# A change to a kernel

A Trainium2 kernel in raw Bass. Each change is traced through the code before it is run; then its result is given, and at the end why.

## The inputs

From the reference program:

~~~python
D_MODEL = 2048
BATCH = 1
SEQ = 512
DEPTH = 1
CHUNK = 64
MEM_LEN = 256
H_A = 16
HKV_A = 2
G_A = H_A // HKV_A
HD_A = 64
WINDOW = 128
W_CH = WINDOW // CHUNK
H_B = 16
HD_B = 64
QBLK = 128
H_C = 4
HD_C = 256
NUM_BUCKETS = 32
MAX_DISTANCE = 128
A_Q = H_A * HD_A
A_KV = HKV_A * HD_A
B_W = H_B * HD_B
C_W = H_C * HD_C
N_BRANCH = 3
BRANCH_W = 1024
LN_EPS = 1e-5
SPLIT_SIZES = (A_Q, A_KV, A_KV, A_Q,
               B_W, B_W, B_W, H_B, B_W,
               C_W, C_W,
               N_BRANCH * D_MODEL)
N_IN = sum(SPLIT_SIZES)
kernel_name = "hybrid_swa_sink_fox_memxattn_deepnorm"
_drawn_inputs = setup_inputs
def setup_inputs(seed: int = 0) -> dict:
    key = jax.random.key(seed)
    ks = jax.random.split(key, 16)
    beta = (8.0 * DEPTH) ** -0.25
    f32 = jnp.float32
    x = jax.random.normal(ks[0], (BATCH, SEQ, D_MODEL), f32)
    mem = jax.random.normal(ks[1], (BATCH, MEM_LEN, D_MODEL), f32)
    ln_in_g = 1.0 + 0.02 * jax.random.normal(ks[2], (D_MODEL,), f32)
    ln_in_b = 0.02 * jax.random.normal(ks[3], (D_MODEL,), f32)
    rel_table = 0.5 * jax.random.normal(ks[4], (NUM_BUCKETS, H_A), f32)
    col_scale = jnp.concatenate([
        jnp.ones((A_Q + A_KV,), f32), jnp.full((A_KV,), beta, f32), jnp.ones((A_Q + 2 * B_W,), f32),
        jnp.full((B_W,), beta, f32), jnp.ones((H_B + B_W + 2 * C_W + N_BRANCH * D_MODEL,), f32)])
    w_in = jax.random.normal(ks[5], (DEPTH, D_MODEL, N_IN), f32) * (D_MODEL ** -0.5) * col_scale
    b_gate = 0.02 * jax.random.normal(ks[6], (DEPTH, N_BRANCH, D_MODEL), f32)
    b_forget = jnp.linspace(1.0, 6.0, H_B, dtype=f32)[None, :] + 0.1 * jax.random.normal(ks[7], (DEPTH, H_B), f32)
    sinks = 0.5 * jax.random.normal(ks[8], (DEPTH, H_A), f32)
    mkv_scale = jnp.concatenate([jnp.ones((C_W,), f32), jnp.full((C_W,), beta, f32)])
    w_mem_kv = jax.random.normal(ks[9], (DEPTH, D_MODEL, 2 * C_W), f32) * (D_MODEL ** -0.5) * mkv_scale
    w_branch = jax.random.normal(ks[10], (DEPTH, N_BRANCH, BRANCH_W, D_MODEL), f32) * (BRANCH_W ** -0.5) * beta
    w_out = jax.random.normal(ks[11], (DEPTH, D_MODEL, D_MODEL), f32) * (D_MODEL ** -0.5) * beta
    ln_g = 1.0 + 0.02 * jax.random.normal(ks[12], (DEPTH, D_MODEL), f32)
    ln_b = 0.02 * jax.random.normal(ks[13], (DEPTH, D_MODEL), f32)
    return {"x": x, "mem": mem, "ln_in_g": ln_in_g, "ln_in_b": ln_in_b, "rel_table": rel_table,
            "w_in": w_in, "b_gate": b_gate, "b_forget": b_forget, "sinks": sinks,
            "w_mem_kv": w_mem_kv, "w_branch": w_branch, "w_out": w_out, "ln_g": ln_g, "ln_b": ln_b}
def setup_inputs(seed=0):
    import zlib
    import numpy as np
    out = dict(_drawn_inputs(seed))
    spreads = {}
    factors = {'mem': 8.0,
     'ln_in_g': 2.772,
     'ln_in_b': 2.939,
     'rel_table': 8.0,
     'b_gate': 8.0,
     'b_forget': 147.072,
     'sinks': 200.0,
     'w_mem_kv': 8.0,
     'ln_g': 24.551,
     'ln_b': 23.453}
    for name, (base, spread) in spreads.items():
        noise = np.random.default_rng([zlib.crc32(name.encode()), seed]).standard_normal(out[name].shape)
        drawn = base * np.exp(spread * noise) if base else spread * noise
        out[name] = __import__('jax').numpy.asarray(drawn.astype(out[name].dtype))
    for name, factor in factors.items():
        out[name] = (out[name] * factor).astype(out[name].dtype)
    return out
~~~

## The kernel

This version passes the check below. Parts that the changes do not touch are left out, as marked.

~~~python
from contextlib import ExitStack
import concourse.bass as bass
from concourse import mybir
F32 = mybir.dt.float32
F32R = mybir.dt.float32r
BF16 = mybir.dt.bfloat16
ALU = mybir.AluOpType
ACT = mybir.ActivationFunctionType
AX = mybir.AxisListType
P = 128
D = 2048
SEQ = 512
# ... lines 13 to 63 left out
PRODUCTS = 7
G1, G5, G6, G2, G7, G3, G4 = range(PRODUCTS)
# ... lines 66 to 73 left out
DOUBLES = BT // 2
OUT_RING = 4
OUT_ORDER = (G1, G3, G5, G2, G6, G7, G4)
OUT_SEQ = [[(p, d) for p in OUT_ORDER for d in range(DOUBLES)] for g in range(OUT_GROUPS)]
OUT_SEQ[0][0:2 * DOUBLES] = [(p, d) for p in (G1, G3) for d in range(3)] + [(G1, 3), (G3, 3)]
OUT_POS = [{pd: n for n, pd in enumerate(seq)} for seq in OUT_SEQ]
def double(g, p, d):
    return PRODUCTS * DOUBLES * g + OUT_POS[g][p, d]
OUT_BASE = PIECES * GROUPS
LEFT_ORDER = [(p, d) for d in range(3) for p in (G5, G3)] + [(G1, d) for d in range(4)]
LEFT_ORDER += [(G3, 3), (G5, 3)] + [(p, d) for p in (G2, G6, G7) for d in range(4)]
# ... lines 85 to 103 left out
def program(nc, x, mem, ln_in_g, ln_in_b, rel_table, w_in, b_gate, b_forget, sinks,
# ... lines 105 to 248 left out
    def left_tiles(p, d):
# ... lines 250 to 253 left out
        first = 4 * d + (2 if p in (G2, G4) else 0)
        tok = {G1: slice(0, HALF), G7: slice(HALF, SEQ), G2: slice(0, SEQ), G4: slice(HALF, SEQ)}[p]
# ... lines 256 to 258 left out
    with ExitStack() as ctx:
# ... lines 260 to 379 left out
        m_summed = sem("merged_sums_ready")
        o_sum = {p: [sem(f"out_weight_sum{n}_{h}_ready") for h in range(2)] for n, p in ((1, G5), (2, G6))}
        o_sum[G7] = [sem("out_weight_sum3_ready")] * 2
# ... lines 383 to 393 left out
        def _(sp):
# ... lines 395 to 435 left out
            def load_group(g):
# ... lines 437 to 443 left out
                for n in range(chunks - RING, chunks):
                    d = n % RING
                    if not first:
                        sp.wait_ge(pc_lo, piece(g - 1, G7, 2 * d + 1) + 1)
# ... lines 448 to 496 left out
            for d in range(DOUBLES):
                load_out("11", w_x, 0, 0, 0, d)
            sp.wait_ge(multiplied, CH_OUT)
            for d in range(DOUBLES):
                load_out("22", w_y, 0, 1, 1, d)
            for d in range(DOUBLES):
                load_out("21", w_z, 0, 1, 0, d)
            sp.wait_ge(o_sum[G4][0], 16 * DOUBLES)
            for d in range(DOUBLES):
                split_done(0, G6, d)
                load_out("11", w_x, 1, 0, 0, d)
            for d in range(DOUBLES):
                split_done(0, G7, d)
                load_out("22", w_y, 1, 1, 1, d)
            for d in range(DOUBLES):
# ... lines 512 to 521 left out
            sp.wait_ge(t_ready, t_index(GROUPS, 1, 2 * DOUBLES))
# ... lines 523 to 532 left out
        def _(pe):
# ... lines 534 to 539 left out
            def chunk(c, per, i, job, jper, part, parts, hi, lo, width, between=None):
# ... lines 541 to 544 left out
                for kk in range(CK):
# ... lines 546 to 549 left out
                    if between and kk in between:
                        between[kk]()
# ... lines 552 to 585 left out
            def mem_chunk(n, between=None):
# ... lines 587 to 600 left out
                for kk in range(2):
# ... lines 602 to 614 left out
                    if between and kk in between:
                        between[kk]()
# ... lines 617 to 691 left out
            left = {G1: h_part(h_both, 0, first_half), G2: h_part(h_both, BT, first_half),
                    G4: h_part(h_both, BT, second_half), G7: h_part(h_both, 0, second_half)}
            for p, n in ((G5, S1), (G6, S2), (G3, S4)):
                left[p] = [h_sum[:, n, v, :, :] for v in range(2)]
            def gate_product(g, p, banks, first, stop, between=None):
                hi, lo = left[p]
                for k in range(BT):
# ... lines 699 to 710 left out
                    if between and k in between:
                        between[k]()
            def gate_group(g):
# ... lines 714 to 734 left out
                gate_product(g, G2, x, True, True)
# ... lines 736 to 738 left out
                gate_product(g, G7, z, False, False)
# ... lines 740 to 752 left out
            def b_pass(i, last_pair=False):
# ... lines 754 to 757 left out
                        pe.wait_ge(cum_loaded, 64 + 64 * i)
                        pe.wait_ge(gated, BT + i)
                    else:
                        pe.wait_ge(b_exp, 4 + 8 * i)
                    blocks = ((1, 1, 0), (0, 0, 0), (2, 0, P), (3, 2, 0))
                    for qb, b, col in blocks:
                        diag = col + qb * P
                        pe.matmul(sc[b][:, diag:diag + P], ident_b[:, :], causal[:, :], start=qb != 2,
                                  stop=False, skip_group_check=True)
                    for qb, b, col in blocks:
                        w = (qb + 1) * P
                        rng = slice(qb * P, (qb + 1) * P)
                        pe.matmul(sc[b][:, col:col + w], b_q1[:, hh, rng], b_k1[:, hh, 0:w],
                                  start=False, stop=False, skip_group_check=True)
                        last = pe.matmul(sc[b][:, col:col + w], b_q2[:, hh, rng], b_k2[:, hh, 0:w],
                                         start=False, stop=True, skip_group_check=True)
                        if qb != 0:
                            last.then_inc(b_scores, 1)
                def b_turn_stage(hh, key_blocks):
                    pe.wait_ge(b_probs, hh + 1 + 2 * i)
                    for kb in key_blocks:
                        fill(FILL_B + 4 * hh + kb, i, 8,
                             [((qb - kb) * P, b_p[:, q_off(qb) + kb * P:q_off(qb) + (kb + 1) * P])
                              for qb in range(kb, TT)])
                def b_values_stage(hh):
                    pe.wait_ge(copied, FILL_B + 4 * hh + 4 + 8 * i)
                    if hh == 0:
                        pe.wait_ge(v_ready, 1 + i)
                        if not last_pair:
                            pe.wait_ge(k_ready, 2 + i)
                    for kb in range(TT):
                        for part in (b_pth, b_ptl):
                            last = pe.matmul((ob, sc[2])[hh][:, kb * P:SEQ],
                                             b_v[:, kb, hh, :, :].rearrange("p x d -> p (x d)"),
                                             part[:, k_off(kb):k_off(kb + 1)],
                                             start=kb == 0 and part is b_pth,
                                             stop=kb == TT - 1 and part is b_ptl)
                    last.then_inc(b_o, 1)
                hooks = {0: {5: lambda: b_scores_stage(0)},
# ... lines 797 to 803 stand in the diff
                for s in range(4):
                    chunk(CH_P + s, 4, i, JOB_P + s // 2, 2, s % 2, 2, h_hi, h_lo, SEQ, hooks[s])
            pe.wait_ge(a21_loaded, 32)
            pe.wait_ge(ev_c12, 2 * KV_GROUPS + 2)
            chunk(CH_B, 0, 0, JOB_B, 0, 0, 2, h_hi, h_lo, SEQ)
            pe.wait_ge(ev_c11, 2 * KV_GROUPS)
            pe.wait_ge(ev_c21, 2 * KV_GROUPS + 2)
            chunk(CH_B + 1, 0, 0, JOB_B, 0, 1, 2, h_hi, h_lo, SEQ, {5: lambda: b_turn_k(1)})
            pe.wait_ge(made, 1)
            with pe.Fori(0, PAIRS - 1) as i:
                b_pass(i)
            b_pass(PAIRS - 1, True)
            def a_turn_v():
                pe.wait_ge(vt_ready, 1)
                fill(FILL_KV, 0, 0, [(t * P, a_vt[:, t * P:(t + 1) * P]) for t in range(TT)])
            for s in range(2):
                chunk(CH_AV + s, 0, 0, JOB_AV, 0, s, 2, h_hi, h_lo, SEQ)
            score_banks = ((sc[0], sc[1]), (sc[2], ob))
            def a_scores_stage(i, g):
                pe.wait_ge(k_ready, PAIRS + 1)
                pe.wait_ge(q_ready, 2 * HC + PAIRS + 1 + i)
                pe.wait_ge(gated, 2 * BT + i)
                for t in range(TT):
                    skip = 64 if t == 0 else 0
                    for hh in range(2):
                        half = slice(hh * 64, hh * 64 + 64)
                        last = pe.matmul(
                            score_banks[t // 2][hh][:, t % 2 * WIN + skip:(t % 2 + 1) * WIN],
                            a_q[half, t * P:(t + 1) * P],
                            a_k[half, g, t * P - 64 + skip:(t + 1) * P], start=True, stop=True)
                    if t % 2:
                        last.then_inc(a_scores, 1)
            def a_turn_stage(i, t):
                tiles = [(hh * P, a_p[:, t, hh, P:2 * P]) for hh in range(2)]
                if t:
                    tiles += [((4 + hh) * 64, a_p[:, t, hh, 0:P]) for hh in range(2)]
                pe.wait_ge(a_probs, t + 1 - 4 + 4 * i)
                fill(FILL_A + t - 4, i, 4, tiles)
            def a_values_stage(i, g):
# ... lines 843 to 916 left out
            def out_double(g, p, d, banks, first, tiles=(0, 1)):
                n = double(g, p, d)
                if g == 0:
                    pe.wait_ge(m_ready, LEFT_AT[G2 if p == G4 else p, d] + 1)
# ... lines 921 to 923 left out
                for j in range(2):
                    wh, wl = (o_ring[n % OUT_RING][:, v, j, :] for v in range(2))
                    for t in tiles:
# ... lines 927 to 931 left out
                        last = pe.matmul(banks[t][:, :], hi[:, j, tok], wh, start=False,
                                         stop=d == DOUBLES - 1 and j == 1, skip_group_check=True)
                if tiles[-1] == 1:
                    last.then_inc(pc_mult, 1)
                elif d == DOUBLES - 1:
                    last.then_inc(tile_done, 1)
            for g in range(OUT_GROUPS):
                z, x, y, w = out_pairs if g == 0 else out_pairs[1:] + out_pairs[0:1]
                banks = {G1: z, G3: x, G5: y, G2: w, G6: z, G7: w, G4: z}
                ev = 2 * (GROUPS + g)
                for p, d in OUT_SEQ[g]:
# ... lines 943 to 946 left out
                    if g == 0 and (p, d) == (G2, 0):
# ... lines 948 to 957 left out
                    if (p, d) == (G7, 0):
# ... lines 959 to 963 left out
                    out_double(g, p, d, banks[p], p in (G1, G3, G5, G2, G7))
# ... lines 965 to 967 left out
            for t in range(2):
                for d in range(DOUBLES):
                    out_double(OUT_GROUPS - 1, G4, d, banks[G4], False, (t,))
        @block.scalar
        def _(act):
# ... lines 973 to 1063 left out
            sources = {G1: w_11, G5: w_11, G6: w_11, G2: w_21, G7: w_12, G3: w_22, G4: w_21}
            loaded = {G1: "11", G2: "21", G3: "22"}
            summed = {G5: 1, G6: 2, G7: 3, G4: 4}
# ... lines 1067 to 1147 left out
            def gate_group(g):
                z, y, x = gate_banks(g)
                for p in range(PRODUCTS):
                    for k in range(BT):
# ... lines 1152 to 1169 left out
                        if k == 3 and p == G2:
                            act.wait_ge(pc_mult, piece(g, G2, 0))
# ... lines 1172 to 1278 left out
                        if not first:
                            a_parts(i)
                        job_done(CH_A + 1, 4, i)
                        act.activation(a_q[:, :], acc[JOB_A % 2][:, :], ACT.Copy, scale=0.125)\
                            .then_inc(q_ready, 1)
                        act.wait_ge(q_ready, 2 * HC + PAIRS + 1 + i)
                        act.sem_inc(acc_free[JOB_A % 2], 1)
                    if s == 3:
                        for t in range(TT):
                            first_key = P if t == 0 else 64
                            if t % 2 == 0:
                                act.wait_ge(a_negmax, t // 2 + 1 + 2 * i)
                                e = sink_exp[:, 2 * t:2 * t + 4]
                                act.activation(e, e, ACT.Exp).then_inc(a_exp, 1)
                            for hh in range(2):
                                c = 2 * t + hh
                                p = a_p[:, t, hh, first_key:2 * P]
                                act.activation(p, p, ACT.Exp, bias=neg_max[:, c:c + 1],
                                               accum_out=row_sum[:, c:c + 1]).then_inc(a_exp, 1)
                    split_hi(CH_A + s, 4, i)
                if at_end:
                    at_end()
                job_done(CH_A + 3, 4, i)
                act.wait_ge(gated, 2 * BT + i)
                tanh_half(JOB_A + 1, a_e[:, :])
            def first_pieces():
                piece_hi(KV_GROUPS, G1, 0)
                piece_hi(KV_GROUPS, G1, 1)
                a_probs_hi(PAIRS, (0, 1))
            a_pass(0, True)
            with act.Fori(1, PAIRS - 1) as i:
                a_pass(i, False)
            a_pass(PAIRS - 1, False, first_pieces)
            a_probs_hi(PAIRS, (2, 3))
            for g in range(KV_GROUPS, GROUPS):
                gate_group(g)
            for n in range(LOOKAHEAD):
                split_hi_now(CH_M + n)
            copy_c21(GROUPS - 1)
            def left_hi(p, d):
                if p == G1:
                    act.wait_ge(m_turned, 4 * d + 4)
                act.wait_ge(m_summed, d + 1 + (DOUBLES if p in (G2, G6, G7) else 0))
                hi, _, unsplit = left_tiles(p, d)
                act.activation(hi, unsplit, ACT.Copy).then_inc(m_hi_ready, 1)
            out_source = {G1: w_x, G5: w_x, G6: w_x, G3: w_y, G7: w_y, G2: w_z, G4: w_z}
            def double_hi(g, p, d):
                n = double(g, p, d)
                if p in (G1, G3, G2):
                    act.wait_ge(pc_loaded[{G1: "11", G3: "22", G2: "21"}[p]][d // 2], 32 * (GROUPS + g + 1))
                elif g and p in (G6, G4):
                    act.wait_ge(t_ready, t_index(GROUPS, 1, d) + (1 if p == G6 else 1 + DOUBLES))
                elif p in (G5, G6):
                    act.wait_ge(o_sum[p][d // 2], 32 * (g + 1))
                else:
                    act.wait_ge(o_sum[p][0], 16 * DOUBLES * (g + 1))
                if n >= OUT_RING:
                    act.wait_ge(pc_mult, OUT_BASE + n - OUT_RING + 1)
                act.activation(o_ring[n % OUT_RING][:, 0, :, :], out_source[p][:, 2 * d:2 * d + 2, :],
                               ACT.Copy).then_inc(pc_hi, 1)
            def turn_merged(nb, j):
                f = FILL_M + 4 * nb + j
                act.wait_ge(filled, f + 1)
                act.activation(merged[:, 4 * nb + j, :], tp[f % 2][:, :], ACT.Copy, scale=0.5)\
                    .then_inc(m_turned, 1)
                act.wait_ge(m_turned, 4 * nb + j + 1)
                act.sem_inc(copied, 1)
            last_m = N_BRANCH * (D // 512) - 1
            for m in range(last_m + 1):
                nb, p = m // N_BRANCH, m % N_BRANCH
                for s in range(4):
                    if nb and p == 0 and s >= 2:
                        turn_merged(nb - 1, 2 * s - 4)
                        turn_merged(nb - 1, 2 * s - 3)
                    split_hi(CH_M + 4 * m + s)
                    if nb == 0 and p < 2:
                        branch_hi(1 - p, 2 * s)
                        branch_hi(1 - p, 2 * s + 1)
                    if m == last_m - 1 and s:
                        left_hi(G5, s - 1)
                        left_hi(G3, s - 1)
                    if m == last_m and s == 0:
                        act.wait_ge(multiplied, CH_OUT - 4)
                        left_hi(G1, 0)
                        left_hi(G1, 1)
                    if m == last_m and s == 1:
                        double_hi(0, G1, 0)
                        double_hi(0, G1, 1)
                    if s == 2:
                        act.wait_ge(gate_biased, m + 1)
                        act.activation(gate[m % 2][:, :, :], gate[m % 2][:, :, :], ACT.Tanh, scale=0.5)\
                            .then_inc(gate_ready, 1)
            act.wait_ge(m_sum, 2 * TT * (D // 512 - 1) + TT)
            double_hi(0, G1, 2)
            job_done(CH_OUT - 1)
            left_hi(G1, 2)
            act.wait_ge(m_sum, 2 * TT * (D // 512))
            double_hi(0, G3, 0)
            turn_merged(D // 512 - 1, 0)
            turn_merged(D // 512 - 1, 1)
            double_hi(0, G3, 1)
            turn_merged(D // 512 - 1, 2)
# ... lines 1381 to 1392 stand in the diff
                        late.update({(G2, 2): (G6, 0), (G2, 3): (G6, 1), (G6, 0): (G6, 2), (G6, 1): (G6, 3)})
                        late.update({(G6, 2): (G7, 0), (G6, 3): (G7, 1), (G7, 0): (G7, 2), (G7, 1): (G7, 3)})
                        if (p, d) in late:
                            left_hi(*late[p, d])
                    z, x, y, w = out_pairs if g == 0 else out_pairs[1:] + out_pairs[0:1]
                    def copy_out(product, pair, buf, done, scale=1.0):
                        act.wait_ge(pc_mult, OUT_BASE + double(g, product, 3) + 1)
                        for t in range(2):
                            act.activation(buf[:, t, :], pair[t][:, :], ACT.Copy, scale=scale).then_inc(done, 1)
                    if (p, d) == (G2, 0):
                        if g:
                            act.wait_ge(st_c21, 16 * (GROUPS + 1))
                        copy_out(G1, z, o_s1, ev_s1)
                    if g and (p, d) == (G2, 1):
                        act.wait_ge(st_c12, 16 * (GROUPS + 1))
                        copy_out(G3, x, o_c12, ev_c12, -1.0)
                    if (p, d) == (G6, 0):
                        act.wait_ge(st_c22, 16 * (GROUPS + g))
                        copy_out(G5, y, o_v, ev_s5, -1.0 if g else 1.0)
                    if g and (p, d) == (G6, 3):
                        act.wait_ge(st_c11, 16 * (GROUPS + 2))
                        copy_out(G2, w, o_s1, ev_c11)
                    if g and (p, d) == (G7, 3):
                        act.wait_ge(st_c12, 16 * (GROUPS + 2))
                        copy_out(G6, z, o_c12, ev_u2, -1.0)
                    if g and (p, d) == (G4, 3):
                        act.wait_ge(st_c12, 16 * (GROUPS + 3))
                        act.wait_ge(st_c22, 16 * (GROUPS + 2))
                        copy_out(G7, w, o_v, ev_c22, -1.0)
                    if g and (p, d) == (G1, 1):
                        act.wait_ge(pc_mult, OUT_BASE + double(0, G7, 3) + 1)
                        act.wait_ge(ev_c22, 2 * GROUPS + 2)
                        act.wait_ge(st_c11, 16 * (GROUPS + 1))
                        for t in range(2):
                            act.activation(o_s1[:, t, :], out_pairs[3][t][:, :], ACT.Copy).then_inc(ev_s5, 1)
            for t in range(TT - 1):
                act.wait_ge(rstd_ready, TT + t + 1)
                act.wait_ge(centred, t + 1)
                act.activation(resid[:, t, :], resid[:, t, :], ACT.Copy, scale=small[:, 3, t:t + 1])\
# ... lines 1432 to 1435 left out
        def _(dve):
# ... lines 1437 to 1562 left out
            sources = {G1: w_11, G5: w_11, G6: w_11, G2: w_21, G7: w_12, G3: w_22, G4: w_21}
# ... lines 1564 to 1568 left out
            def weight_sum(g, t, k):
# ... lines 1570 to 1580 left out
                else:
                    dve.wait_ge(pc_lo, piece(g, G2, k) + 1)
# ... lines 1583 to 1708 left out
            for k in range(4):
                sums_in[G6, 2 * k + 1], sums_in[G2, 2 * k] = (3, k), (3, k + 4)
                sums_in[G7, 2 * k + 1], sums_in[G3, 2 * k] = (4, k), (4, k + 4)
# ... lines 1712 to 1716 left out
            def gate_group(g):
                table = first_sums if g in (0, KV_GROUPS) else sums_in
                z, y, x = gate_banks(g)
                for p in range(PRODUCTS):
                    for k in range(BT):
# ... lines 1722 to 1729 left out
                        if k == 5 and p == G3:
                            dve.wait_ge(pc_mult, piece(g, G7, 0))
# ... lines 1732 to 1766 left out
                last.then_inc(q_ready, 1)
                dve.wait_ge(q_ready, 2 * HC + count)
                dve.sem_inc(free, 1)
            def k_lo(count):
                dve.wait_ge(b_k_hi, 2 * count)
                for hh in range(2):
                    half, other = slice(hh * 64, hh * 64 + 64), slice(64 - hh * 64, P - hh * 64)
                    dve.tensor_tensor(b_k2[half, hh, :], ob[half, :], b_k1[half, hh, :].bitcast(F32), ALU.subtract)
                    last = dve.tensor_copy(b_k2[other, hh, :], b_k1[half, hh, :].bitcast(F32))
                last.then_inc(k_ready, 1)
            for s in range(2):
                split_lo(CH_B + s)
            k_lo(1)
            q_lo(1, acc[JOB_B % 2], acc_free[JOB_B % 2])
            def b_pass(i, last_pair=False):
                steps = Steps(dve, dve_sums, 3, i, base=7 * BT)
                def b_max(hh):
                    for n, (b, parts) in enumerate(((1, ((1, 0),)), (0, ((0, 0), (2, P))), (2, ((3, 0),)))):
                        dve.wait_ge(b_scores, 3 * hh + n + 1 + 6 * i)
                        for qb, col in parts:
                            last = dve.tensor_reduce(neg_max[:, 4 * hh + qb:4 * hh + qb + 1],
                                                     sc[b][:, col:col + (qb + 1) * P], AX.X, ALU.max,
                                                     negate=True)
                        last.then_inc(b_negmax, 1)
                def b_normalise(hh):
                    dve.wait_ge(b_exp, 4 * hh + 4 + 8 * i)
                    steps.mark(dve.reciprocal(row_inv[:, 4 * hh:4 * hh + 4], row_sum[:, 4 * hh:4 * hh + 4]))
                    steps.settle()
                    for qb in range(TT):
                        p = b_p[:, q_off(qb):q_off(qb + 1)]
                        last = dve.tensor_scalar(p, p, row_inv[:, 4 * hh + qb:4 * hh + qb + 1], None,
                                                 ALU.mult)
                    last.then_inc(b_probs, 1)
                def b_probs_lo(hh, key_blocks):
                    for kb in key_blocks:
                        f = FILL_B + 4 * hh + kb
                        rng = slice(k_off(kb), k_off(kb + 1))
                        dve.wait_ge(b_pt_hi, 2 * HC + 4 * hh + kb + 1 + 8 * i)
                        dve.tensor_tensor(b_ptl[:, rng], tp[f % 2][:, 0:(TT - kb) * P],
                                          b_pth[:, rng].bitcast(F32), ALU.subtract).then_inc(copied, 1)
# ... lines 1807 to 1812 stand in the diff
                    if s == 2:
                        b_max(1)
                        b_probs_lo(0, (0, 1))
                        if not last_pair:
                            k_lo(2 + i)
                        b_probs_lo(0, (2, 3))
                        b_normalise(1)
                    split_lo(CH_P + s, 4, i)
                    if s == 1:
                        dve.wait_ge(b_v_hi, 1 + i)
                        dve.tensor_tensor(b_v[:, :, :, 1, :], b_v_raw[:, :, :, 1, :],
# ... lines 1824 to 1830 stand in the diff
                for hh in range(2):
                    half = slice(hh * 64, hh * 64 + 64)
                    dve.wait_ge(b_part_ready, hh + 1 + 2 * i)
                    dve.tensor_tensor(b_sum[half, :], (ob, sc[2])[hh][0:64, :], b_part[:, hh, :], ALU.add)\
                        .then_inc(b_summed, 1)
                dve.wait_ge(b_summed, 2 + 2 * i)
                dve.tensor_tensor(b_sum[:, :], b_sum[:, :], b_e[:, :], ALU.mult).then_inc(gated, 1)
                steps.close()
            with dve.Fori(0, PAIRS - 1) as i:
                b_pass(i)
            b_pass(PAIRS - 1, True)
            dve.memset(a_p[:, :, :, 0:64], 0.0).then_inc(a_padded, 1)
            for s in range(2):
                split_lo(CH_AV + s)
            score_banks = ((sc[0], sc[1]), (sc[2], ob))
            def a_probs_lo(i, tiles):
                for t in tiles:
                    f = FILL_A + t - 4
                    n = 3 * P if t else 2 * P
                    dve.wait_ge(a_pt_hi, t + 1 - 4 + 4 * i)
                    dve.tensor_tensor(a_ptl[:, t, 0:n], tp[f % 2][:, 0:n], a_pth[:, t, 0:n].bitcast(F32),
                                      ALU.subtract).then_inc(copied, 1)
            def a_probs_stage(i, steps):
                for tp2 in range(2):
                    dve.wait_ge(a_scores, tp2 + 1 + 2 * i)
                    if tp2 == 0:
                        steps.settle()
                        parts = ((0, 1, 64), (1, 2, 0))
                    else:
                        parts = ((2, 4, 0),)
                    for t0, t1, first in parts:
                        n = t1 - t0
                        for hh in range(2):
                            scores = score_banks[tp2][hh][:, t0 % 2 * WIN:(t0 % 2 + n) * WIN]
                            steps.mark(dve.tensor_tensor(
                                a_p[:, t0:t1, hh, 64 + first:2 * P],
                                scores.rearrange("p (t k) -> p t k", t=n)[:, :, first:WIN],
                                a_bias[:, hh:hh + 1, first:WIN].broadcast_to((P, n, WIN - first)),
                                ALU.add))
# ... lines 1870 to 1937 left out
                a_pass(i, False)
            a_pass(PAIRS - 1, False, first_pieces)
            a_probs_lo(PAIRS, (2, 3))
            for g in range(KV_GROUPS, GROUPS):
                gate_group(g)
            for n in range(LOOKAHEAD):
                split_lo_now(CH_M + n)
            def gate_rows(m):
                dve.wait_ge(gate_loaded[m % 2], 32 * (m // 2 + 1))
                dve.tensor_tensor(gate[m % 2][:, :, :], gate[m % 2][:, :, :],
                                  gate_bias[m % 2][:, :].unsqueeze(1).broadcast_to((P, TT, 512)), ALU.add)\
                    .then_inc(gate_biased, 1)
            def add_branch(m):
                nb, p = m // N_BRANCH, m % N_BRANCH
                dve.wait_ge(gate_ready, m + 1)
                if p == 0:
                    if nb:
                        dve.wait_ge(filled, FILL_M + 4 * nb)
                    else:
                        dve.wait_ge(st_c21, 16 * GROUPS)
                        dve.wait_ge(st_c22, 16 * GROUPS)
                for t in range(TT):
                    if t < TT - 1:
                        dve.wait_ge(m_done, (TT - 1) * m + t + 1)
                    else:
                        job_done(CH_M + 4 * m + 3)
                    dst = sums if p == 0 else gate[m % 2]
                    dve.scalar_tensor_tensor(out=dst[:, t, :], in0=gate[m % 2][:, t, :], scalar=1.0,
                                             in1=m_banks[(TT * m + t) % 6][:, :], op0=ALU.add,
                                             op1=ALU.mult).then_inc(m_free, 1)
                if m == last_m:
                    left_lo(G1, 2)
                if p:
                    dve.wait_ge(m_free, TT * (m + 1))
                    for t in range(TT):
                        done = 2 * TT * nb + TT * (p - 1) + t
                        if p == 2:
                            dve.wait_ge(m_sum, done - TT + 1)
                        dve.tensor_tensor(sums[:, t, :], sums[:, t, :], gate[m % 2][:, t, :], ALU.add)\
# ... lines 1977 to 1983 stand in the diff
                dve.wait_ge(m_turned, 4 * d + 4)
# ... lines 1985 to 1990 stand in the diff
                dve.tensor_tensor(s4, s4, a12, ALU.subtract).then_inc(m_summed, 1)
            def merged_s2(d):
                s3, a22 = merged[:, 4 * d:4 * d + 2, HALF:SEQ], merged[:, 4 * d + 2:4 * d + 4, HALF:SEQ]
                dve.scalar_tensor_tensor(out=m_s2_raw[:, 1, 2 * d:2 * d + 2, :], in0=a22, scalar=-1.0, in1=s3,
                                         op0=ALU.mult, op1=ALU.subtract).then_inc(m_summed, 1)
            def left_lo(p, d):
                dve.wait_ge(m_hi_ready, LEFT_AT[p, d] + 1)
                hi, lo, unsplit = left_tiles(p, d)
                dve.tensor_tensor(lo, unsplit, hi.bitcast(F32), ALU.subtract).then_inc(m_ready, 1)
            out_source = {G1: w_x, G5: w_x, G6: w_x, G3: w_y, G7: w_y, G2: w_z, G4: w_z}
            def double_lo(g, p, d):
                n = double(g, p, d)
                dve.wait_ge(pc_hi, OUT_BASE + n + 1)
                hi, lo = (o_ring[n % OUT_RING][:, v, :, :] for v in range(2))
                dve.tensor_tensor(lo, out_source[p][:, 2 * d:2 * d + 2, :], hi.bitcast(F32), ALU.subtract)\
                    .then_inc(pc_lo, 1)
            for m in range(last_m + 1):
                nb, p = m // N_BRANCH, m % N_BRANCH
                for s in range(4):
                    if s == 0 and m:
                        add_branch(m - 1)
                    split_lo(CH_M + 4 * m + s)
                    if nb == 0 and p < 2:
                        branch_lo(1 - p, 2 * s)
                        branch_lo(1 - p, 2 * s + 1)
                    if m == last_m - 1 and s < 3:
                        merged_sums(s)
                    if m == last_m - 1 and s == 3:
                        for d in range(2):
                            left_lo(G5, d)
                            left_lo(G3, d)
                    if m == last_m and s == 0:
                        left_lo(G5, 2)
                        left_lo(G3, 2)
                    if m == last_m and s == 1:
                        left_lo(G1, 0)
                        left_lo(G1, 1)
                    if m == last_m and s >= 2:
                        double_lo(0, G1, s - 2)
                    if s == 1:
                        gate_rows(m)
            double_lo(0, G1, 2)
# ... lines 2033 to 2042 stand in the diff
            def moments(t):
                steps.settle()
                dve.bn_aggr(mv[:, t, :], stats2[:, t, :, :]).then_inc(var_ready, 1)
            def centre(t, cols):
                dve.wait_ge(var_ready, TT + t + 1)
                dve.wait_ge(rows2_loaded, 32)
                z = resid[:, t, cols]
                return dve.scalar_tensor_tensor(out=z, in0=z, scalar=mv[:, t, 0:1], in1=g2_row[:, cols],
                                                op0=ALU.subtract, op1=ALU.mult)
            def add_rows(t, quarter, what, op):
                rows = resid[:, t, quarter * 512:(quarter + 1) * 512]
                return dve.tensor_tensor(rows, rows, what, op)
            def multiplied_through(g, p):
                dve.wait_ge(pc_mult, OUT_BASE + double(g, p, DOUBLES - 1) + 1)
            def quarter_11():
                w = out_pairs[3]
                multiplied_through(0, G2)
                dve.wait_ge(ev_s1, 2 * GROUPS + 2)
                for t in range(2):
                    dve.tensor_tensor(o_s1[:, t, :], w[t][:, :], o_s1[:, t, :], ALU.add).then_inc(ev_c11, 1)
            def third_sum():
                z = out_pairs[0]
                multiplied_through(0, G6)
                dve.wait_ge(ev_s5, 2 * GROUPS + 2)
                for t in range(2):
                    dve.tensor_tensor(o_v[:, t, :], z[t][:, :], o_v[:, t, :], ALU.add).then_inc(ev_u2, 1)
            def quarter_12():
                x = out_pairs[1]
                dve.wait_ge(ev_u2, 2 * GROUPS + 2)
                dve.wait_ge(st_c12, 16 * GROUPS)
                for t in range(2):
                    dve.scalar_tensor_tensor(out=o_c12[:, t, :], in0=x[t][:, :], scalar=-1.0,
                                             in1=o_v[:, t, :], op0=ALU.mult, op1=ALU.subtract)\
                        .then_inc(ev_c12, 1)
            def quarter_22():
                w = out_pairs[3]
                multiplied_through(0, G7)
                dve.wait_ge(ev_c12, 2 * GROUPS + 4)
                for t in range(2):
                    dve.scalar_tensor_tensor(out=o_v[:, t, :], in0=w[t][:, :], scalar=-1.0,
                                             in1=o_v[:, t, :], op0=ALU.mult, op1=ALU.subtract)\
                        .then_inc(ev_c22, 1)
            def quarter_21():
                z = out_pairs[0]
                multiplied_through(0, G4)
                dve.wait_ge(ev_s5, 2 * GROUPS + 4)
                for t in range(2):
                    dve.tensor_tensor(o_s1[:, t, :], z[t][:, :], o_s1[:, t, :], ALU.add).then_inc(ev_c21, 1)
            late = {(G5, 2): (G2, 0), (G5, 3): (G2, 1), (G2, 0): (G2, 2), (G2, 1): (G2, 3)}
            late.update({(G2, 2): (G6, 0), (G2, 3): (G6, 1), (G6, 0): (G6, 2), (G6, 1): (G6, 3)})
            late.update({(G6, 2): (G7, 0), (G6, 3): (G7, 1), (G7, 0): (G7, 2), (G7, 1): (G7, 3)})
            for g in range(OUT_GROUPS):
# ... lines 2095 to 2101 stand in the diff
                    if g == 0 and (p, d) == (G6, 3):
                        quarter_11()
                    if g == 0 and (p, d) == (G7, 3):
                        third_sum()
                    if g == 0 and (p, d) == (G4, 0):
                        quarter_12()
                    if g == 0 and (p, d) == (G4, 3):
                        quarter_22()
                    if g == 0:
                        continue
                    if (p, d) == (G1, 3):
                        quarter_21()
                    rows = slice(2 * d, 2 * d + 2)
                    if p == G5:
                        dve.wait_ge(pc_lo, OUT_BASE + double(1, G5, d) + 1)
                        dve.tensor_tensor(w_x[:, rows, :], w_x[:, rows, :], w_y[:, rows, :], ALU.add)\
                            .then_inc(t_ready, 1)
                    if p == G2:
                        dve.wait_ge(pc_lo, OUT_BASE + double(1, G2, d) + 1)
                        dve.wait_ge(t_ready, t_index(GROUPS, 1, d) + 1)
                        dve.tensor_tensor(w_z[:, rows, :], w_z[:, rows, :], w_x[:, rows, :], ALU.add)\
                            .then_inc(t_ready, 1)
                    if p == G6:
                        dve.wait_ge(resid_loaded[d // 2], 16)
                        stats_tile(d, 0)
                        stats_tile(d, 1)
                    if (p, d) == (G4, 0):
                        dve.wait_ge(st_c11, 16 * (GROUPS + 3))
                        for t in range(2):
                            stats_tile(t, 2)
                    if (p, d) == (G4, 1):
                        dve.wait_ge(st_c12, 16 * (GROUPS + 4))
                        for t in range(2):
                            stats_tile(t, 3)
                            moments(t)
                    if p == G4 and d >= 2:
                        centre(d - 2, slice(0, D)).then_inc(centred, 1)
            z, w = out_pairs[1], out_pairs[0]
            multiplied_through(1, G7)
# ... lines 2141 to 2170 left out
        def _(pool):
# ... lines 2172 to 2275 left out
            def store_group(g):
                if g == KV_GROUPS - 1:
                    pool.wait_ge(pc_mult, piece(g, G7, BT))
# ... lines 2279 to 2284 left out
                if g == GROUPS - 1:
                    pool.wait_ge(pc_mult, piece(g, G7, BT))
# ... lines 2287 to 2391 left out
            for g in range(OUT_GROUPS):
                for p, d in OUT_SEQ[g]:
                    if p in (G1, G3, G5, G2):
                        pool.wait_ge(pc_lo, OUT_BASE + double(g, p, d) + 1)
                    if g and p == G5:
                        pool.wait_ge(t_ready, t_index(GROUPS, 1, d) + 1)
                        sum_out(g, G7, d, w_y, out_weights(g, 0, 1, d))
                    if p == G1:
                        sum_out(g, G5, d, w_x, out_weights(g, 0, 1, d))
                    if g == 0 and p == G3:
                        sum_out(g, G7, d, w_y, out_weights(g, 0, 1, d))
                    if g == 0 and p == G5:
                        sum_out(g, G6, d, w_x, out_weights(g, 1, 1, d))
                    if g == 0 and p == G2:
# ... lines 2406 to 2492 left out
~~~

## The check

Each version is built for the chip and then run in the instruction-level simulator with its race detector on. The run must end, and the outputs must be finite and agree with the reference within bounds. A version can fail by a data race, a semaphore race, a deadlock, NaN or inf, wrong values, a read of memory that it has not written, or a refusal by the build. The simulator fills memory that was never written with NaN and refuses most reads of bytes that still belong to an earlier tile.

## Change 1, to the kernel above

~~~diff
--- before.py
+++ after.py
@@ -797,7 +797,7 @@
                          1: {7: lambda: b_scores_stage(1)},
                          2: {0: lambda: b_turn_stage(0, (0, 1)), 3: lambda: b_turn_stage(0, (2, 3)),
                              7: lambda: b_values_stage(0)},
-                         3: {2: lambda: b_turn_stage(1, (0, 1)), 4: lambda: b_turn_stage(1, (2, 3)),
+                         3: {2: lambda: b_turn_stage(1, (0, 1)), 5: lambda: b_turn_stage(1, (2, 3)),
                              7: lambda: b_values_stage(1)}}
                 if not last_pair:
                     hooks[2][1] = lambda: b_turn_k(2 + i)
@@ -1381,12 +1381,14 @@
             turn_merged(D // 512 - 1, 3)
             double_hi(0, G3, 2)
             left_hi(G1, 3)
+            double_hi(0, G1, 3)
             left_hi(G3, 3)
+            double_hi(0, G3, 3)
             left_hi(G5, 3)
             for g in range(OUT_GROUPS):
                 z = out_pairs[g]
                 for n, (p, d) in enumerate(OUT_SEQ[g]):
-                    if g or n >= 6:
+                    if g or n >= 8:
                         double_hi(g, p, d)
                     if g == 0:
                         late = {(G5, 2): (G2, 0), (G5, 3): (G2, 1), (G2, 0): (G2, 2), (G2, 1): (G2, 3)}
@@ -1807,6 +1809,7 @@
                 for s in range(4):
                     if s == 3:
                         b_probs_lo(1, (0, 1))
+                        b_probs_lo(1, (2, 3))
                     if s == 1:
                         b_max(0)
                         b_normalise(0)
@@ -1824,7 +1827,6 @@
                                           b_v[:, :, :, 0, :].bitcast(F32), ALU.subtract).then_inc(v_ready, 1)
                     if s == 2 and not last_pair:
                         q_lo(2 + i, acc[JOB_P % 2], acc_free[JOB_P % 2])
-                b_probs_lo(1, (2, 3))
                 silu(JOB_P + 1, 2, i, b_e[:, :], b_e[:, :], 2 * HC + 1 + i, steps)
                 silu_done(JOB_P + 1, 2, i)
                 dve.wait_ge(br_stored, 16 * HC + 16 * i)
@@ -1977,7 +1979,7 @@
                             .then_inc(m_sum, 1)
             last_m = N_BRANCH * (D // 512) - 1
             steps = Steps(dve, dve_once, OUT_STEPS, base=LN_STEPS + F_STEPS + PRESET_STEPS)
-            def merged_sums(d):
+            def merged_sums(d, between=None):
                 a11, a21 = merged[:, 4 * d:4 * d + 2, 0:HALF], merged[:, 4 * d:4 * d + 2, HALF:SEQ]
                 a12, a22 = merged[:, 4 * d + 2:4 * d + 4, 0:HALF], merged[:, 4 * d + 2:4 * d + 4, HALF:SEQ]
                 s1, s4 = (s[:, 1, 2 * d:2 * d + 2, :] for s in (m_s1_raw, m_s4_raw))
@@ -1985,6 +1987,8 @@
                 steps.mark(dve.tensor_tensor(s1, a22, a21, ALU.subtract))
                 steps.settle()
                 steps.mark(dve.tensor_tensor(a21, a11, a21, ALU.subtract))
+                if between:
+                    between()
                 steps.settle()
                 steps.mark(dve.tensor_tensor(s4, a21, a22, ALU.add))
                 steps.settle()
@@ -2033,10 +2037,13 @@
             add_branch(last_m)
             double_lo(0, G3, 0)
             double_lo(0, G3, 1)
-            merged_sums(3)
-            double_lo(0, G3, 2)
-            left_lo(G1, 3)
+            def first_needed():
+                double_lo(0, G3, 2)
+                left_lo(G1, 3)
+                double_lo(0, G1, 3)
+            merged_sums(3, first_needed)
             left_lo(G3, 3)
+            double_lo(0, G3, 3)
             left_lo(G5, 3)
             def stats_tile(t, q):
                 steps.mark(dve.bn_stats(stats2[:, t, q, :], resid[:, t, 512 * q:512 * (q + 1)]))
@@ -2095,7 +2102,7 @@
                 for n, (p, d) in enumerate(OUT_SEQ[g]):
                     if g == 0 and p == G5:
                         merged_s2(d)
-                    if g or n >= 6:
+                    if g or n >= 8:
                         double_lo(g, p, d)
                     if g == 0 and (p, d) in late:
                         left_lo(*late[p, d])
~~~

### Trace

1. The hunks, in order.
 - PE, `hooks[3]`: `b_turn_stage(1, (2, 3))` moves from key 4 to key 5 of the last chunk of a B pass. It touches `tp`, `filled`, `copied`, `b_p`.
 - ACT, after the branch loop: adds `double_hi(0, G1, 3)` after `left_hi(G1, 3)` and `double_hi(0, G3, 3)` after `left_hi(G3, 3)`; the loop guard goes from `n >= 6` to `n >= 8`. It touches `o_ring`, `pc_hi`, `pc_mult`, `pc_loaded`.
 - DVE, `b_pass`: `b_probs_lo(1, (2, 3))` moves from after the `s` loop to the head of `s == 3`. It touches `b_ptl`, `tp`, `copied`, `b_pt_hi`.
 - DVE, `merged_sums`: gains a `between` callback after the mark of `a21 = a11 - a21`.
 - DVE tail: `first_needed` (`double_lo(0, G3, 2)`, `left_lo(G1, 3)`, `double_lo(0, G1, 3)`) is run as `between` of `merged_sums(3)`; `double_lo(0, G3, 3)` is added after `left_lo(G3, 3)`.
 - DVE, output loop: the guard goes from `n >= 6` to `n >= 8`.

2. The PE hook. Head 1's values sit at key 7 and wait `copied >= FILL_B + 4 + 4 + 8*i`. Fills for key blocks 0 and 1 are at key 2, those for 2 and 3 now at key 5, still ahead of 7. The order of fills on the PE queue is unchanged, so the parity `f % 2` of the `tp` slots is unchanged too. This one is only a matter of position.

3. The DVE move in `b_pass`. Can `b_probs_lo(1, (2, 3))`, now ahead of `split_lo(CH_P + 3, 4, i)`, starve PE of a chunk that PE needs to reach key 5? The passing order already puts `b_probs_lo(1, (0, 1))` ahead of that split, and it needs the fill made at key 2 of the same chunk s = 3. So that chunk must have been split before the call, and keys 2 to 5 lie in one chunk. The calls `split_lo_now(CH_M + n)` for `n in range(LOOKAHEAD)` agree: the split works ahead. ACT's matching order for `b_pt_hi` is among left-out lines, so its side cannot be closed from print. Nothing printed shows a cycle here.

4. The numbering of doubles. `OUT_SEQ[0][0:8]` is (G1,0), (G1,1), (G1,2), (G3,0), (G3,1), (G3,2), (G1,3), (G3,3), so n = 0 to 7. ACT's printed order for `pc_hi` is G1 0, G1 1, G1 2, G3 0, G3 1, G3 2, then G1 3 and G3 3. That gives n = 0..7 in sequence. The loop resumes at n = 8, so no double is issued twice or lost. DVE: G1 0..2, G3 0, G3 1, then G3 2 (n = 5), G1 3 (n = 6), G3 3 (n = 7), then 8. The `pc_lo` count matches as well.

5. Ring slots of `o_ring` for the early calls. (G1,3) has n = 6, slot 2, and waits `pc_mult >= OUT_BASE + 3`, meaning (G1,2) is multiplied. (G3,3) has n = 7, slot 3, and waits `OUT_BASE + 4`, meaning (G3,0) is multiplied. PE's multiplication of (G1,2) needs `m_ready` for left (G1,2), given by DVE's `left_lo(G1, 2)` inside `add_branch(last_m)`; (G3,0) needs left (G3,0), done in the loop. Both come earlier than the new waits on both engines. The ring itself makes no cycle.

6. The `between` callback. Where does it sit relative to the increment of `m_summed`? The whole body of `merged_sums` is printed between the diff and the listing: wait on `m_turned`; `s1 = a22 - a21`; settle; `a21 = a11 - a21`; `between()`; settle; `s4 = a21 + a22`; settle; and last `dve.tensor_tensor(s4, s4, a12, ALU.subtract).then_inc(m_summed, 1)`. So the only increment comes after the callback returns.

7. The value of `m_summed` at the callback. `merged_sums(0)`, `(1)` and `(2)` run at `m == last_m - 1` and give 3. `merged_s2` also increments it, but only in the output loop, later on the same queue. The threshold `d + 1 + (DOUBLES if p in (G2, G6, G7) else 0)` agrees with four plain sums first and the `s2` sums after. At the callback in `merged_sums(3)` the value is 3.

8. What the callback waits for. `double_lo(0, G3, 2)` waits `pc_hi >= OUT_BASE + 6`. ACT issues `double_hi(0, G3, 2)` before `left_hi(G1, 3)`; it needs `pc_mult >= OUT_BASE + 2`, already reachable. That first call passes. Next, `left_lo(G1, 3)` runs `dve.wait_ge(m_hi_ready, LEFT_AT[p, d] + 1)`. `LEFT_ORDER` has six G5/G3 entries, then (G1,0) to (G1,3) at indexes 6 to 9, so with `LEFT_AT` as the index in that order (its definition is left out) the threshold is 10.

9. Who gives the tenth `m_hi_ready`? ACT's earlier calls are G5/G3 for d = 0..2 (six), then G1 0, 1 and 2: nine. The tenth is `left_hi(G1, 3)`. Its waits are `if p == G1: act.wait_ge(m_turned, 4 * d + 4)` and then, at outer indentation and so for G1 also, `act.wait_ge(m_summed, d + 1 + (...))`. With p = G1 and d = 3 that is `m_summed >= 4`.

10. Following it through: `m_turned` reaches 16 by `turn_merged(D // 512 - 1, 3)`, so the first wait passes. The second needs the fourth increment of `m_summed`, which sits behind `between()` in DVE's queue. DVE sits in `left_lo(G1, 3)` waiting for `m_hi_ready` 10; ACT sits in `left_hi(G1, 3)` waiting for `m_summed` 4. The Trainium skill's page on PSUM calls the ScalarE and VectorE queues strict FIFO, so neither engine can pass its wait to reach what the other needs. Before the change `merged_sums(3)` ended before `left_lo(G1, 3)`, so the increment went out and ACT moved.

11. Could something else free the pair? PE needs `m_ready` for (G1,3), which `left_lo(G1, 3)` gives, so PE stops at n = 6. No printed line elsewhere increments `m_summed` or `m_hi_ready`, and any extra increment would break the thresholds of step 7. The cycle does not depend on timing.

12. Remaining place: the in-place write of `a21` before the callback. `left_lo(G1, 3)` reads `unsplit`, by `tok = slice(0, HALF)` the first half of the tokens, while `a21` lies in `HALF:SEQ`. That read and that write do not overlap, hence no race between the two.

13. Weighing. Ring, numbering and the B-pass moves show no fault in print; the B pass runs earlier, with ACT's side unseen. The certain fault is the two-engine cycle at `left_lo(G1, 3)` inside `merged_sums(3)`, met on every schedule. The forecast is that the run stops there, with DVE waiting on `m_hi_ready` and ACT on `m_summed`.

Verdict before the run: it deadlocks (chance of passing: 4 in 100).

### Result

The version deadlocked.

~~~text
DeadlockException: Deadlock detected!
simulate(): machine quiescent with 18 timeline(s) still parked — deadlock:
  core 0 I-11045: parked on SemWait { wait: SyncWait { sync_type: semaphore, id: 240, ant_name: Some("merged_sums_ready"), wait_mode: sem_ge_imm, wait_value: Some(4), wait_reg: None }, receive_overhead_ns: 8 }
  core 0 I-14490: parked on SemWait { wait: SyncWait { sync_type: semaphore, id: 236, ant_name: Some("merged_hi_ready"), wait_mode: sem_ge_imm, wait_value: Some(10), wait_reg: None }, receive_overhead_ns: 7 }
[cut]
~~~

## Trying a fix

Step 10 found it: `merged_sums_ready` 4 is ACT's `m_summed` wait in `left_hi(G1, 3)`, and `merged_hi_ready` 10 is DVE's in `left_lo(G1, 3)`, run by `between()`. The message is cut after these two. G1 needs turned tiles, not the fourth sum, so ACT's threshold must stop at 3.

~~~diff
--- before.py
+++ after.py
@@ -1319,5 +1319,6 @@
                 if p == G1:
                     act.wait_ge(m_turned, 4 * d + 4)
-                act.wait_ge(m_summed, d + 1 + (DOUBLES if p in (G2, G6, G7) else 0))
+                summed_before = min(d + 1, DOUBLES - 1) if p == G1 else d + 1
+                act.wait_ge(m_summed, summed_before + (DOUBLES if p in (G2, G6, G7) else 0))
                 hi, _, unsplit = left_tiles(p, d)
                 act.activation(hi, unsplit, ACT.Copy).then_inc(m_hi_ready, 1)
~~~

ACT now passes at `m_summed` 3 and gives `m_hi_ready` 10; `pc_hi` for (G1, 3) follows once (G1, 2) is multiplied, so the callback returns and the fourth sum goes out. Other thresholds stay. ACT's read of tokens 0 to HALF may now overlap DVE's write of `a21` in HALF to SEQ, which is disjoint. The left-out tile views and ACT's side of the B pass remain the risk, a moderate one. Chance of passing: 82 in 100.

The patched version passed the check.

The run confirms that a threshold capped at 3 for G1 ends the cycle; it was not run on a chip. This cures the fault, gives up no part of the change, and keeps waits on the sums that G1's printed tokens do not need. That G1 needs only turned tiles rests partly on left-out lines of `left_tiles`. The hunks were not tested singly.

## Why change 1 failed

A wait may not stand ahead of an increment on its own queue when the producer it waits for needs that increment first. The rule comes from the code's semaphore counts and from the PSUM page, where the ScalarE and VectorE queues are strict FIFO. Before the change, the straight order of `merged_sums(3)` and then `left_lo(G1, 3)` kept it. A chip would hang as well (not run).

The trace in hindsight. The forecast was right, by the true cause. Steps 6 to 10 decide it, and the message bears out both thresholds. Step 8 took its threshold from `LEFT_AT`, whose definition is left out, and the message settles it. Step 3 left ACT's side of `b_pt_hi` open and leaned on an inference that chunks are split ahead; the patched version keeps that move and passes, so the doubt is settled for this check. The same run supports steps 4, 5 and 12.

To carry over. When a wait is moved ahead of an increment on the same queue, as by a callback inside a routine, follow the awaited semaphore to its producer and check that none of the producer's own earlier waits needs that delayed increment, directly or through another engine.
